# A change to a kernel

A Trainium2 kernel in raw Bass. Each change is traced through the code before it is run; then its result is given, and at the end why.

## The inputs

From the reference program:

~~~python
D_MODEL = 1024
BATCH = 1
SEQ = 256
DEPTH = 1
GRID_W = 64
CTX_LEN = 256
SSD_EXPAND = 2
D_INNER = SSD_EXPAND * D_MODEL
SSD_HEADDIM = 64
SSD_HEADS = D_INNER // SSD_HEADDIM
SSD_GROUPS = 4
SSD_STATE = 128
SSD_CONV = 5
SSD_CHUNK = 128
D_BC = SSD_GROUPS * SSD_STATE
D_XBC = D_INNER + 2 * D_BC
POOL_WINDOWS = (2, 4, 8, 16)
POOL_WIDTH = D_MODEL
POOL_GROUPS = len(POOL_WINDOWS)
POOL_GROUP_DIM = POOL_WIDTH // POOL_GROUPS
IN_SPLITS = (D_INNER, D_INNER + D_XBC, D_INNER + D_XBC + 2 * SSD_HEADS,
             D_INNER + D_XBC + 2 * SSD_HEADS + POOL_WIDTH)
IN_COLS = IN_SPLITS[-1] + 2 * D_MODEL
MOE_GROUPS = 4
MOE_EXPERTS_PER_GROUP = 8
MOE_EXPERTS = MOE_GROUPS * MOE_EXPERTS_PER_GROUP
MOE_TOP_K = 2
D_EXPERT = 512
MOE_BLOCK = 256
DEEPNORM_ALPHA = (2.0 * DEPTH) ** 0.25
DEEPNORM_BETA = (8.0 * DEPTH) ** -0.25
NORM_EPS = 1e-5
DEPTH_2 = 2
D_FF = 2816
GLA_HEADS = 4
GLA_DK = 64
GLA_DV = 128
GLA_QK = GLA_HEADS * GLA_DK
GLA_V = GLA_HEADS * GLA_DV
NA_KH = 8
def setup_inputs(seed=0):
    out = dict(first_inputs(seed))
    for name, value in second_inputs(seed + 1).items():
        if name != "x":
            out[name + "_2"] = value
    return out
def setup_inputs(seed=0):
    import zlib
    import numpy as np
    out = dict(_drawn_inputs(seed))
    spreads = {}
    factors = {'ctx': 3.426,
     'b_gate': 3.067,
     'conv_b': 5.387,
     'd_skip': 8.0,
     'b_router_group': 8.0,
     'b_router_expert': 3.37,
     'gla_wg2_b_2': 2.858,
     'gla_norm_g_2': 8.0,
     'mla_q_norm_g_2': 8.0,
     'mla_kv_norm_g_2': 8.0,
     'na_rpb_2': 5.151}
    for name, (base, spread) in spreads.items():
        noise = np.random.default_rng([zlib.crc32(name.encode()), seed]).standard_normal(out[name].shape)
        drawn = base * np.exp(spread * noise) if base else spread * noise
        out[name] = __import__('jax').numpy.asarray(drawn.astype(out[name].dtype))
    for name, factor in factors.items():
        out[name] = (out[name] * factor).astype(out[name].dtype)
    return out
~~~

## The kernel

This version passes the check below. Parts that the changes do not touch are left out, as marked.

~~~python
from contextlib import ExitStack
import concourse.bass as bass
from concourse import mybir
import numpy as np
F32 = mybir.dt.float32
F32R = mybir.dt.float32r
U32 = mybir.dt.uint32
ALU = mybir.AluOpType
ACT = mybir.ActivationFunctionType
AX = mybir.AxisListType
MUL, ADD, SUB, MIN, MAX = ALU.mult, ALU.add, ALU.subtract, ALU.min, ALU.max
ALPHA1 = 2.0 ** 0.25
# ... lines 13 to 64 left out
        same = (i[:, None] // (2 * h)) == (i[None, :] // (2 * h))
# ... lines 66 to 80 left out
        self.sem, self.n, self.at, self.known = sem, 0, {}, False
    def __call__(self, *name):
        self.n += 1
        self.at[name] = self.n
        return self.sem, 1
    def note(self, *name):
        self.at[name] = self.n
    def of(self, *name):
        assert not self.known or name in self.at, name
        return self.sem, self.at.get(name, 0)
# ... lines 91 to 95 left out
        self.name, self.sems, self.raws, self.plan, self.first = name, sems, raws, [], {}
# ... lines 97 to 102 left out
    def then_inc(self, sem, n):
        return self
# ... lines 105 to 107 left out
        self.e, self.K, self.seen, self.jobs, self.at, self.tick = e, K, {}, [], 0, tick
        self.enter("main")
    def wait_ge(self, sem, n):
        if n > self.seen.get(sem.name, 0):
            self.seen[sem.name] = n
            if self.e:
                self.e.wait_ge(sem, n)
# ... lines 115 to 140 left out
    def mm(self, o, w, x, start, stop, skip=False):
        if not self.e:
            return NOTHING
        if skip:
            return self.e.matmul(o, w, x, start=start, stop=stop, skip_group_check=True)
        return self.e.matmul(o, w, x, start=start, stop=stop)
# ... lines 147 to 155 left out
    def bank(self, *name, lo=None, hi=None):
        lo, hi = self.lo if lo is None else lo, self.hi if hi is None else hi
        self.bi += 1
        if self.bi >= hi or self.bi < lo:
            self.bi = lo
        return self.hold(self.bi, *name)
    def hold(self, i, *name):
        held = self.K.freed.get(self.holder[i], [])
        assert not self.K.known or self.holder[i] is None or held, self.holder[i]
        name = (self.K.now, *name)
        self.holder[i] = name
        self.K.bank_of[name] = i
        return self.K.banks[i], held
    def weights(self, name, lead, row, kt, col, cols, split, runs=False):
        K, j = self.K, self.take()
# ... lines 171 to 180 left out
        self.ring.first[name] = self.j
# ... lines 182 to 184 left out
    def tt(self, o, a, b, op):
        return self.e.tensor_tensor(o, a, b, op) if self.e else NOTHING
# ... lines 187 to 192 left out
    def stt(self, o, a, s, b, o1, o2):
        return self.e.scalar_tensor_tensor(out=o, in0=a, scalar=s, in1=b, op0=o1, op1=o2) if self.e else NOTHING
    def cp(self, o, a):
        return self.e.tensor_copy(o, a) if self.e else NOTHING
    def rec(self, x):
        return self.e.reciprocal(x, x) if self.e else NOTHING
# ... lines 199 to 204 left out
    def fill(self, o, v):
        return self.e.memset(o, v) if self.e else NOTHING
# ... lines 207 to 214 left out
        K, ring = self.K, self.ring
# ... lines 216 to 235 left out
    def act(self, o, a, f, **k):
        return self.e.activation(o, a, f, **k) if self.e else NOTHING
# ... lines 238 to 242 left out
        K, ring = self.K, self.ring
# ... lines 244 to 256 left out
class Sync(Engine):
# ... lines 258 to 261 left out
    def cst(self, key, dst, rows=128, off=0, n=None):
        n = n or dict(CST)[key]
        return self.dma(dst, self.K.dram["cst"][0:rows, COFF[key] + off:COFF[key] + off + n])
    def load(self, upto):
        K, ring = self.K, self.ring
        while self.j < min(upto, len(ring.plan)):
            j = self.j
            name, lead, row, kt, col, cols, split, runs = ring.plan[j]
            before = j - ring.depth
# ... lines 271 to 285 left out
        self.t, self.n, self.at = t, n, 0
    def get(self, *dims):
        k = 1
        for d in dims:
            k *= d
        a = self.t[:, self.at:self.at + k]
        self.at += k
        assert self.at <= self.n, (self.at, self.n)
        if len(dims) == 2:
            return a.rearrange("p (a b) -> p a b", a=dims[0])
        if len(dims) == 3:
            return a.rearrange("p (a b c) -> p a b c", a=dims[0], b=dims[1])
        return a
# ... lines 299 to 301 left out
    def view(self, kt, n, at=0):
# ... lines 303 to 308 left out
        self.name, self.lead, self.order, self.v0, self.bias, self.dst, self.half, self.base = \
# ... lines 310 to 314 left out
def prod(T, o, w, ws, x, xs, first, last, skip=False):
# ... lines 316 to 321 left out
def linear_pe(T, K, tag, name, lead, kt, c0, nt, x, n, row=0, xk=None, bg=True, per=None, after=None):
    pe = K.pe
    per = per or SLOT // kt // 128
    for a in range(0, nt, per):
# ... lines 326 to 328 left out
        if xk and a == 0:
            bs = []
# ... lines 331 to 361 left out
def tiles(P, kt, nt, bg=True, per=None):
    per = per or SLOT // kt // 128
# ... lines 364 to 373 left out
        b, held = T.bank("turned", c)
# ... lines 375 to 382 left out
        b, held = T.bank("row", c)
# ... lines 384 to 400 left out
        S.act(K.mrow[c % 2][:, :], K.ps("row", c)[:, 0:128], ACT.Copy).then_inc(*act("row", c))
# ... lines 402 to 405 left out
        c, at = job.base + s - 1, job.order[s - 1]
# ... lines 407 to 415 left out
def scaled_act(S, K, tag, k, src, n, sc, sh, tmp, waits):
# ... lines 417 to 423 left out
    for a, z, v in HALVES[n]:
        S.act(tb[:, a:z], src[:, a:z], ACT.Identity, scale=sc(k, v), bias=sh(k, v)).then_inc(*act())
    S.wait_ge(*act.last)
    S.act(K.AH[:, k * n:(k + 1) * n], tb, ACT.Copy).then_inc(*act(tag, "hi", k))
def scaled_dve(V, K, tag, k, n, tmp):
    V.wait_ge(*K.act.of(tag, "hi", k))
    V.tt(K.AL[:, k * n:(k + 1) * n], tmp[:, k % 2, 0:n], K.AH[:, k * n:(k + 1) * n].bitcast(F32),
# ... lines 431 to 446 stand in the diff
        if m == 7:
            add(7)
    return after
def residual_dve(V, K, tag, m, x, n, gate, waits):
# ... lines 451 to 454 left out
    for a, z, v in HALVES[n]:
# ... lines 456 to 493 stand in the diff
                V.ts(x[:, k, :], x[:, k, :], K.v(g, k), K.v(b, k), MUL, ADD).then_inc(*dve(tag, "normed", k))
        if k >= 2 and post:
            post(k - 2)
class Lead:
    def __init__(self, tag, mod, base, n, x, tmp):
        self.tag, self.n, self.x, self.tmp = tag, n, x, tmp
        self.sc, self.sh = lambda k, v: mod[:, base + 8 + k, v:v + 1], lambda k, v: mod[:, base + k, v:v + 1]
def lead_act(S, K, lead, norm):
    return lambda k: scaled_act(S, K, lead.tag, k, lead.x[:, k, :], lead.n, lead.sc, lead.sh, lead.tmp,
                                [K.dve.of(norm, "normed", k)])
def lead_dve(V, K, lead):
    return lambda k: scaled_dve(V, K, lead.tag, k, lead.n, lead.tmp)
# ... lines 506 to 509 left out
class Kern:
    def __init__(self, nc, dram, out, ctx):
# ... lines 512 to 518 left out
        sb = self.sb
# ... lines 520 to 532 left out
        self.X = sb("X", [128, 8, 512], F32)
# ... lines 534 to 540 stand in the diff
        self.mod2 = [sb(f"mod2{i}", [128, 72, 2], F32) for i in range(2)]
# ... lines 542 to 545 left out
        half = (2, 8)
        self.first = Job("w_ada", None, (0, 8, 2, 10, 4, 12, 6, 14), 0, self.v("b_ada", 0, 48), self.mod1, (), 0)
# ... lines 548 to 551 left out
        self.one, self.route = One(self), Route(self)
# ... lines 553 to 567 left out
    def sb(self, name, shape, dt, ctx=None):
        return (ctx or self.ctx).enter_context(self.nc.sbuf_tensor(name, shape, dt))
    def v(self, key, i=0, n=1):
        return self.vec[:, VOFF[key] + i:VOFF[key] + i + n]
# ... lines 572 to 574 left out
    def ps(self, *name):
        return self.banks[self.bank_of.get((self.now, *name), 0)]
    def free(self, tick, *name):
        name = (self.now, *name)
        held = [h for h in self.freed.get(name, []) if h[0] is not tick.sem]
        self.freed[name] = held + [tick.last]
# ... lines 581 to 585 left out
def setup_sp(D, K):
    D.dma(K.vec[:, :], K.dram["vec"]).then_inc(K.loaded["first"], 16)
    D.cst("ident", K.ident[:, :]).then_inc(K.loaded["first"], 16)
    D.load(NSLOT)
# ... lines 590 to 597 stand in the diff
    for i, key in enumerate(("c", "cc", "c2", "cc2")):
        S.act(K.CS[:, :, i], K.v(key, 0, 8), ACT.Silu).then_inc(*K.act("cs"))
def setup_dve(V, K):
    dve, q = K.dve, K.quarters[:, :]
    V.fill(K.CS[:, :, :], 0.0).then_inc(*dve("cs zero"))
    V.wait_ge(K.loaded["first"], 32)
# ... lines 604 to 606 left out
    for key, n in (("b_ada", 1), ("ada_b", 2)):
# ... lines 608 to 615 left out
class One:
    def __init__(self, K):
        self.ctx = ExitStack()
        NAR = 19900
        A = Arena(K.sb("ar1", [128, NAR], F32, self.ctx), NAR)
# ... lines 621 to 626 left out
        self.tmp = A.get(2, 512)
# ... lines 628 to 630 left out
        A.at = base
# ... lines 632 to 634 left out
        A.at = base
# ... lines 636 to 640 left out
        self.sil, self.sq = [A.get(256) for _ in range(2)], [A.get(256) for _ in range(2)]
        self.rz, self.merged = A.get(256), A.get(8, 256)
# ... lines 643 to 647 left out
        self.XL = K.X[:, :, 256:512]
# ... lines 649 to 660 left out
    for key, dst in (("triu", o.triu), ("tril", o.tril)):
# ... lines 662 to 669 left out
    b, held = T.bank("tok")
# ... lines 671 to 686 left out
def xbc_act(S, K):
    o, pe, dve, act = K.one, K.pe, K.dve, K.act
    S.wait_ge(K.loaded["x"], 32)
    S.jobs = [K.first]
# ... lines 691 to 694 left out
    S.jobs = [K.later, K.ada2[0]]
    for _ in tiles(S, 8, 1):
# ... lines 697 to 702 left out
        S.act(o.e1[0:32, 0:256], o.acs[0:32, 0:256], ACT.Exp, bias=o.acs[0:32, 255:256],
              scale=-1.0).then_inc(*act("tail"))
        S.act(o.e1[32:64, 0:256], o.acs[32:64, 0:256], ACT.Exp, bias=o.acs[32:64, 0:1],
              scale=-1.0).then_inc(*act("tail"))
# ... lines 707 to 717 left out
    for name, m in conv_tiles(S):
# ... lines 719 to 734 left out
        S.act(a[:, sl, :], p[:, sl, 0:256], ACT.Identity, scale=K.v("conv_w", m),
              bias=K.v("conv_b", m)).then_inc(*act("tap", m))
# ... lines 737 to 742 left out
    V.jobs = [K.first]
# ... lines 744 to 747 left out
    V.jobs = [K.later, K.ada2[0]]
# ... lines 749 to 800 left out
def ssd_pe(T, K):
# ... lines 802 to 804 left out
        b, held = T.bank(*key)
# ... lines 806 to 832 left out
    for g in range(4):
# ... lines 834 to 855 left out
        T.hi = 6
        for r in range(8 + LAG):
            n = 16 * g + 2 * r
            if r < 8:
                bs = []
# ... lines 861 to 873 left out
        T.hi = 8
# ... lines 875 to 972 left out
def merge_pe(T, K):
# ... lines 974 to 977 left out
    T.hi = 7
    ssq, held = T.hold(7, "ssq")
    for w in held:
# ... lines 981 to 992 stand in the diff
    for g in range(4):
# ... lines 994 to 1011 left out
def merge_act(S, K):
    o, pe, dve, act, pool = K.one, K.pe, K.dve, K.act, K.pool
    meet(S, K, "ssd end")
    for m in tiles(S, 8, 8):
        S.wait_ge(*pe.of("u", m))
        S.act(o.u[:, m, :], K.ps("u", m)[:, 0:256], ACT.Copy).then_inc(*act("u"))
        K.free(act, "u", m)
    for m in tiles(S, 8, 16):
# ... lines 1020 to 1025 left out
        S.wait_ge(*dve.of("yz", m))
        if m > 1:
# ... lines 1028 to 1039 stand in the diff
    for m in tiles(S, 16, 8):
        pass
# ... lines 1042 to 1044 left out
    for m in range(8):
        S.wait_ge(*dve.of("yp", m))
        S.act(o.v8.hi[:, m, :], o.yp[:, m, :], ACT.Copy).then_inc(*act("v8", m))
    def merged_split(m):
        S.wait_ge(*pool.of("merged", m))
        S.act(o.vm.hi[:, m, :], o.merged[:, m, :], ACT.Copy).then_inc(*act("vm", m))
# ... lines 1051 to 1058 left out
    act.note("out1 end")
def merge_dve(V, K):
    o, pe, dve, act, pool = K.one, K.pe, K.dve, K.act, K.pool
    meet(V, K, "ssd end")
    for m in tiles(V, 8, 8):
        pass
# ... lines 1065 to 1079 stand in the diff
        K.free(dve, "ya", m)
    for g in range(4):
# ... lines 1082 to 1108 left out
def merge_pool(G, K):
# ... lines 1110 to 1116 left out
    def then(r):
        r.then_inc(*pool())
        G.wait_ge(*pool.last)
# ... lines 1120 to 1164 left out
    G.ts(o.XL, o.XL, ALPHA1, None, MUL).then_inc(*pool("x1"))
    pool.note("out1 end")
# ... lines 1167 to 1175 stand in the diff
        self.oh, self.ex = A.get(2, 4), A.get(2, 4)
        self.key, self.les, self.o1, self.o2, self.le2, self.t8, self.u8 = (A.get(2, 8) for _ in range(7))
        self.pos, self.cnt = A.get(2, 32), A.get(4)
        self.flag = K.sb("flag", [128, 3], mybir.dt.int32, self.ctx)
        self.XL = K.X[:, :, 256:512]
# ... lines 1181 to 1197 left out
def route_pe(T, K):
# ... lines 1199 to 1203 left out
        b, held = T.bank("logits", j)
# ... lines 1205 to 1211 left out
    b, held = T.bank("pos")
# ... lines 1213 to 1218 left out
    T.mm(b[:, 64:96], K.ones[:, 0:128], o.MK[:, 1, :], False, True).then_inc(*pe("pos"))
    pe.note("route end")
def route_act(S, K):
    o, dve, act, mod = K.route, K.dve, K.act, K.mod1
    meet(S, K, "out1 end")
    def post(k):
# ... lines 1225 to 1231 stand in the diff
    S.act(o.w0, o.w0, ACT.Exp).then_inc(*act("second"))
    act.note("route end")
# ... lines 1234 to 1240 stand in the diff
        K.free(dve, "logits", j)
    V.wait_ge(K.loaded["router"], 128)
    def then(r, *name):
        r.then_inc(*dve(*name))
        V.wait_ge(*dve.last)
# ... lines 1246 to 1305 left out
        P.seen = {}
# ... lines 1307 to 1314 left out
    P.seen = seen
class Every:
    def __init__(self, K):
        ctx = ExitStack()
        NAR = 9600
        A = Arena(K.sb("ar_all", [128, NAR], F32, ctx), NAR)
# ... lines 1321 to 1333 left out
def every_pe(T, K):
    o, r, pe, dve, act = K.every, K.route, K.pe, K.dve, K.act
    early_landed(T, K)
    T.lo, T.hi, T.holder = 0, 4, [None] * 8
# ... lines 1338 to 1341 left out
        b, held = T.bank("wbc", e)
# ... lines 1343 to 1352 left out
        for half in range(2):
# ... lines 1354 to 1364 left out
    for e in range(32):
        for p in range(2):
# ... lines 1367 to 1370 left out
            bs = []
# ... lines 1372 to 1393 left out
    T.lo, T.hi, T.holder = 0, 8, [None] * 8
# ... lines 1395 to 1477 left out
        NAR = 2100
        A = Arena(K.sb("ar_some", [128, NAR], F32, ctx), NAR)
# ... lines 1480 to 1511 left out
    T.lo, T.hi, T.holder = 0, 4, [None] * 8
    def bank(*name):
        b, held = T.bank(*name)
        for w in held:
            T.wait_ge(*w)
        return b
# ... lines 1518 to 1593 left out
    T.lo, T.hi, T.holder = 0, 8, [None] * 8
# ... lines 1595 to 1720 left out
        NAR = 1762
        A = Arena(K.sb("ar_few", [128, NAR], F32, ctx), NAR)
# ... lines 1723 to 1748 left out
def few_pe(T, K):
    o, r, pe, dve, act = K.few, K.route, K.pe, K.dve, K.act
    T.holder = [None] * 8
    def bank(i, *name):
        b, held = T.hold(i, *name)
        for w in held:
            T.wait_ge(*w)
        return b
# ... lines 1757 to 1782 left out
    for what, e in few_steps():
# ... lines 1784 to 1824 left out
        elif what == "down":
            T.wait_ge(*dve.of("hid", e))
            bs = [bank(2 + half, "ye", e, half) for half in range(2)]
# ... lines 1828 to 1840 left out
    T.holder = [None] * 8
def few_act(S, K):
# ... lines 1843 to 1859 left out
    for what, e in few_steps():
# ... lines 1861 to 1874 left out
        elif what == "down":
# ... lines 1876 to 1878 left out
            for half in range(2):
                S.wait_ge(*pe.of("ye", e, half))
                S.act(o.YE.hi[:, 512 * half:512 * half + 512], K.ps("ye", e, half)[:, :], ACT.Copy,
                      scale=o.wsum[:, e:e + 1]).then_inc(*act("ye", e, half))
# ... lines 1883 to 1952 left out
    T.holder = [None] * 8
    for i in range(4):
        T.hold(4 + i, "moe", i)
    T.bi = 4
    after = mean_pe(T, K, "out2", o.XL, 256, bank=3)
# ... lines 1958 to 1961 left out
def after_act(S, K):
# ... lines 1963 to 1965 left out
    def half(k, s, v, i):
        if k > 1:
            S.wait_ge(*dve.of("f1i0h", v, k - 2))
        tb = K.tmp2[:, i, :]
        S.act(tb, K.X[:, k, s:s + 256], ACT.Identity, scale=m2[:, 8 + k, v:v + 1],
              bias=m2[:, k, v:v + 1]).then_inc(*act())
        S.wait_ge(*act.last)
        S.act(K.AH[:, k * 512 + s:k * 512 + s + 256], tb, ACT.Copy).then_inc(*act("f1i0h", "hi", k))
        act.note("f1i0h", v, k)
    def post(k):
        S.wait_ge(*dve.of("out2", "normed", k))
        half(k, 256, 0, 2 + k % 2)
# ... lines 1978 to 1984 stand in the diff
    V.enter("rest")
    V.wait_ge(*K.pool.of("x2"))
    for m in range(8):
        V.stt(o.XL[:, m, :], K.ps("moe", m // 2)[:, 256 * (m % 2):256 * (m % 2) + 256], mod[:, 40 + m, 0:1],
              o.XL[:, m, :], MUL, ADD).then_inc(*dve("out2", "x", m))
        K.free(dve, "moe", m // 2)
    def half(k, s, v, i):
        at = slice(k * 512 + s, k * 512 + s + 256)
        V.wait_ge(*act.of("f1i0h", v, k))
        V.tt(K.AL[:, at], K.tmp2[:, i, :], K.AH[:, at].bitcast(F32), SUB).then_inc(*dve("f1i0h", "lo", k))
        dve.note("f1i0h", v, k)
# ... lines 1996 to 2002 stand in the diff
    lead_pool(G, K, "f1i0h", K.X)
    K.pool.note("lead end")
class Ffn:
    def __init__(self, K, l, win, wout, base, n, prev, nxt):
        ctx = ExitStack()
# ... lines 2008 to 2016 stand in the diff
        self.lead = nxt and Lead(*nxt, self.X, self.tmp)
        self.passes = ((0, 12, f"{self.tag}d0"), (12, 10, f"{self.tag}d1"))
        ctx.close()
def ffn_pe(T, K, f, job=None):
    pe, dve, act, n, tag = K.pe, K.dve, K.act, f.n, f.tag
    ready = row_ready(K, tag + "h")
    for first, cnt, down in f.passes:
        for m0 in range(first, first + cnt, 2):
            j, w = T.weights(f.win, f.l, 0, 8, m0 * 128, 256, True)
            cut_taken(T, K, j)
            bs = []
# ... lines 2028 to 2050 left out
        linear_pe(T, K, down, f.wout, f.l, cnt, 0, 8, f.B, n, row=first * 128, bg=False,
                  after=mean_pe(T, K, down, f.X, n) if first else None)
# ... lines 2053 to 2057 left out
def ffn_act(S, K, f, job=None):
    pe, dve, act, n, tag = K.pe, K.dve, K.act, f.n, f.tag
    meet(S, K, f.prev)
    for first, cnt, down in f.passes:
        for m in range(first, first + cnt):
# ... lines 2063 to 2072 left out
            if first:
                S.wait_ge(*pe.of(f.passes[0][2]))
            S.act(f.B.hi[:, m - first, 0:n], f.pr[:, i, 0:n], ACT.Copy).then_inc(*act(tag, "hi", m))
        for m in tiles(S, cnt, 8, bg=False):
            pass
# ... lines 2078 to 2084 stand in the diff
    meet(V, K, f.prev)
    for first, cnt, down in f.passes:
        for m in range(first, first + cnt):
# ... lines 2088 to 2098 left out
            V.tt(f.B.lo[:, m - first, 0:n], f.pr[:, i, 0:n], f.B.hi[:, m - first, 0:n].bitcast(F32),
                 SUB).then_inc(*dve(tag, "lo", m))
        for m in tiles(V, cnt, 8, bg=False):
# ... lines 2102 to 2108 stand in the diff
    if f.lead:
        lead_pool(G, K, f.lead.tag, f.X)
# ... lines 2111 to 2115 left out
        for tt in range(4):
# ... lines 2117 to 2129 left out
        for tt in range(4):
# ... lines 2131 to 2137 left out
class Even:
    def __init__(self, K):
        ctx = ExitStack()
        NAR = 19900
        A = Arena(K.sb("ar3", [128, NAR], F32, ctx), NAR)
        self.oT = A.get(4, 512)
        base = A.at
        self.qT, self.kT, self.vt, self.r = A.get(2, 512), A.get(2, 512), A.get(4, 512), A.get(4, 512)
        self.bs = [A.get(2, 512) for _ in range(2)]
# ... lines 2147 to 2153 left out
        A.at = att_at
# ... lines 2155 to 2158 left out
        A.at = glam_at
        self.cq = A.get(3, 512)
# ... lines 2161 to 2167 stand in the diff
        self.v2, self.oM = A.get(4, 512), A.get(4, 512)
        self.cos, self.sin, self.rsw = A.get(256), A.get(256), A.get(64)
        self.P, self.PT = [A.get(512) for _ in range(3)], [A.get(4, 128) for _ in range(2)]
# ... lines 2171 to 2177 stand in the diff
        self.states = [(d, n, tt) for d, order in ((0, (0, 1, 2)), (1, (1, 0, 3))) for n, tt in enumerate(order)]
        self.levels = [(lv, d) for lv in range(7) for d in range(2)]
# ... lines 2180 to 2193 left out
    for key, dst in (("cos", o.cos), ("sin", o.sin), ("rsw", o.rsw)):
        D.cst(key, dst).then_inc(K.loaded["rope"], 16)
def gla_pe(T, K):
    o, pe, dve, act, pool = K.even, K.pe, K.dve, K.act, K.pool
    def bank(*name):
        b, held = T.bank(*name)
        for w in held:
            T.wait_ge(*w)
        return b
# ... lines 2203 to 2222 left out
    for n, (d, at, tt) in enumerate(o.states):
# ... lines 2224 to 2234 left out
    def pairs(n, k, q):
        for tp in range(2):
            bs = [bank("att", n, p, tp) for p in range(2)]
# ... lines 2238 to 2254 left out
    def read(hd):
        ft, p = hd // 2, hd % 2
        b = bank("read", hd)
        for tt in range(4):
            s = slice(tt * 128, tt * 128 + 128)
            inter = [(d, o.before[d][tt]) for d in range(2) if tt in o.before[d]]
            r = T.mm(b[:, s], o.vt[:, tt, hd * 128:hd * 128 + 128], o.ATT[p][tt // 2][:, (tt % 2) * 2 + ft, :], True,
                     not inter)
            for x, (d, n) in enumerate(inter):
# ... lines 2264 to 2279 stand in the diff
    meet(S, K, "f1i0 end")
# ... lines 2281 to 2286 left out
    for m in tiles(S, 8, 2, bg=False):
        S.wait_ge(*pe.of("gq", m))
        S.act(o.qT[:, m, :], K.ps("gq", m)[:, :], ACT.Copy, scale=0.125).then_inc(*act("gq"))
        K.free(act, "gq", m)
    for m in tiles(S, 8, 1):
        S.wait_ge(*pe.of("glr", m))
        S.act(o.lr[0:32], K.ps("glr", m)[0:32, :], ACT.Copy).then_inc(*act("glr"))
# ... lines 2294 to 2311 left out
    def decayed(n):
        d, at, tt = o.states[n]
        s, last = slice(tt * 128, tt * 128 + 128), tt * 128 + (127 if d == 0 else 0)
# ... lines 2315 to 2317 left out
        for ft in range(2):
            S.act(o.kds[n % 2][:, ft, :], o.bs[d][:, ft, s], ACT.Exp, bias=o.bs[d][:, ft, last:last + 1],
                  scale=-1.0).then_inc(*act())
# ... lines 2321 to 2342 left out
    for m in tiles(S, 8, 3, bg=False):
        S.wait_ge(*pe.of("cq", m))
        S.act(o.cq[:, m, :], K.ps("cq", m)[:, :], ACT.Copy).then_inc(*act("cq"))
        K.free(act, "cq", m)
    for hd in range(4):
        S.wait_ge(*dve.of("o", hd))
        if hd > 1:
# ... lines 2350 to 2358 stand in the diff
            for m in tiles(S, 8, 1, bg=False):
                S.wait_ge(*pe.of("ck", m))
                S.act(o.ck[:, m, :], K.ps("ck", m)[:, :], ACT.Copy).then_inc(*act("ck"))
                K.free(act, "ck", m)
        if hd == 1:
            for m in tiles(S, 8, 1, bg=False):
                S.wait_ge(*pe.of("krr", m))
                S.act(o.krr[Q, :], K.ps("krr", m)[Q, :], ACT.Copy).then_inc(*act("krr"))
                K.free(act, "krr", m)
    act.note("gla end")
def gla_dve(V, K):
    o, pe, dve, act = K.even, K.pe, K.dve, K.act
    meet(V, K, "f1i0 end")
    def then(r, *name):
        r.then_inc(*dve(*name))
        V.wait_ge(*dve.last)
    def decay(n):
        d, ft = n // 2, n % 2
        z, e1, e2, one, e3 = o.z, o.e1, o.e2, o.lp, o.KQ[0][:, 0, :]
# ... lines 2378 to 2392 left out
        for tt in range(4):
# ... lines 2394 to 2416 left out
        tt = o.states[n][2]
# ... lines 2418 to 2420 left out
    for n, (d, at, tt) in enumerate(o.states):
# ... lines 2422 to 2477 left out
    def read(hd):
# ... lines 2479 to 2496 stand in the diff
    meet(G, K, "f1i0 end")
    G.fill(o.WG[0:32], 0.0).then_inc(*pool("wg zero"))
    pool.note("gla in")
    meet(G, K, "gla in")
    for n, (lv, d) in enumerate(o.levels):
# ... lines 2502 to 2516 left out
def latent_pe(T, K):
    o, pe, dve, act = K.even, K.pe, K.dve, K.act
    def bank(*name):
        b, held = T.bank(*name)
        for w in held:
            T.wait_ge(*w)
        return b
    T.mark("latent")
    for i, nt in enumerate((1, 3)):
# ... lines 2526 to 2532 stand in the diff
    for hd in range(4):
        T.mm(bank("kn", hd)[:, :], w[:, 0, 256 * hd:256 * hd + 128], o.ck[:, 0, :], True,
             True).then_inc(*pe("kn", hd))
        b = bank("v2", hd)
        for tt in range(4):
            r = T.mm(b[:, tt * 128:tt * 128 + 128], o.ck[:, 0, tt * 128:tt * 128 + 128],
                     w[:, 0, 256 * hd + 128:256 * hd + 256], True, True)
        r.then_inc(*pe("v2", hd))
    pe.note("w", T.ring.name, j)
    for p in range(2):
        j, w = T.weights("uq", None, 0, 3, 384 * p, 384, False)
        T.wait_ge(*T.ring.landed(j))
        T.wait_ge(*dve.of("cnorm", 1))
        for hd in (2 * p, 2 * p + 1):
# ... lines 2547 to 2579 left out
    linear_pe(T, K, "eout", "ewo", None, 8, 0, 8, o.h, 512, xk=row_ready(K, "mixed"),
              after=mean_pe(T, K, "eout", K.X, 512))
    pe.note("even out")
    meet(T, K, "even out")
    norm_pe(T, K, "eout", 512, o.sq)
    pe.note("even end")
# ... lines 2586 to 2602 stand in the diff
        S.wait_ge(*pe.of("kn", hd))
        S.act(o.kn[:, hd, :], K.ps("kn", hd)[:, :], ACT.Copy).then_inc(*act("kn"))
        K.free(act, "kn", hd)
    for p in range(2):
        S.take()
        for hd in (2 * p, 2 * p + 1):
            S.wait_ge(*pe.of("qn", hd))
            S.act(o.qn[:, hd, :], K.ps("qn", hd)[:, :], ACT.Copy).then_inc(*act("qn"))
            K.free(act, "qn", hd)
            S.wait_ge(*pe.of("qr", hd))
            S.act(o.qr[Q, hd, :], K.ps("qr", hd)[Q, :], ACT.Copy).then_inc(*act("qr"))
# ... lines 2614 to 2618 left out
    for n in range(19):
        if n < 16:
# ... lines 2621 to 2625 left out
            S.act(o.P[i][:, 0:nk], K.ps("msc", n)[:, 0:nk], ACT.Exp, bias=o.st[:, 4 * i:4 * i + 1],
                  scale=192.0 ** -0.5, accum_out=o.st[:, 4 * i + 1:4 * i + 2]).then_inc(*act("mexp", n))
            K.free(act, "msc", n)
        S.step()
        if n >= 3:
            hd, qt, nk = o.work[n - 3]
            S.wait_ge(*pe.of("mval", n - 3))
            S.act(o.oM[:, hd, qt * 128:qt * 128 + 128], K.ps("mval", n - 3)[:, 0:128],
                  ACT.Copy).then_inc(*act("mval", n - 3))
# ... lines 2635 to 2638 left out
    for m in tiles(S, 8, 8):
# ... lines 2640 to 2646 stand in the diff
    meet(V, K, "gla end")
# ... lines 2648 to 2658 stand in the diff
        V.cp(o.v2[:, :, hd * 128:hd * 128 + 128],
             K.ps("v2", hd)[:, :].rearrange("p (a b) -> p a b", a=4)).then_inc(*dve("v2"))
        K.free(dve, "v2", hd)
# ... lines 2662 to 2676 left out
    for n in range(19):
# ... lines 2678 to 2694 left out
        if 1 <= n < 17:
# ... lines 2696 to 2698 left out
            then(V.rec(sm))
            then(V.ts(o.P[i][:, 0:nk], o.P[i][:, 0:nk], sm, None, MUL), "mshare", n - 1)
    for m in tiles(V, 8, 8):
        residual_dve(V, K, "eout", m, K.X, 512, lambda m, v: K.mod2[0][:, 40 + m, v:v + 1],
# ... lines 2703 to 2709 stand in the diff
    meet(G, K, "even out")
    lead_pool(G, K, "f2i0h", K.X)
    K.pool.note("even end")
class Odd:
    def __init__(self, K):
        ctx = ExitStack()
        NAR = 20044
        A = Arena(K.sb("ar4", [128, NAR], F32, ctx), NAR)
        self.TT = A.get(16, 384)
        self.qT, self.kT, self.vt = A.get(8, 256), A.get(8, 512), A.get(4, 1024)
        self.P = [A.get(512) for _ in range(3)]
        self.PT = [A.get(4, 256) for _ in range(2)]
        self.st, self.nm = A.get(12), A.get(64)
# ... lines 2723 to 2729 stand in the diff
def odd_sp(D, K):
    o = K.odd
    D.load(D.ring.first["odd"] + 5)
# ... lines 2733 to 2737 left out
    def bank(*name):
        b, held = T.bank(*name)
        for w in held:
            T.wait_ge(*w)
        return b
# ... lines 2743 to 2772 left out
def odd_act(S, K):
# ... lines 2774 to 2784 left out
    for n in range(36):
# ... lines 2786 to 2790 left out
        if n >= 4 and n % 2 == 0:
# ... lines 2792 to 2796 left out
            if n % 4 == 2:
                S.wait_ge(*act.last)
                S.wait_ge(*pe.of("nv read"))
                S.act(o.v8.hi[:, n // 4 - 1, :], o.qT[:, n // 4 - 1, :], ACT.Copy).then_inc(*act("near", "hi",
                                                                                               n // 4 - 1))
        if 2 <= n < 34:
# ... lines 2803 to 2806 left out
            S.act(o.PT[hd % 2][:, :, qt * 128:qt * 128 + 128],
                  K.ps("npt", n - 2)[:, :].rearrange("p (a b) -> p a b", a=4), ACT.Copy).then_inc(*act("npt", n - 2))
            K.free(act, "npt", n - 2)
    for m in tiles(S, 8, 8):
# ... lines 2811 to 2817 stand in the diff
    meet(V, K, "f1i1 end")
    def then(r, *name):
        r.then_inc(*dve(*name))
        V.wait_ge(*dve.last)
# ... lines 2822 to 2826 left out
    V.wait_ge(*K.pool.of("bias"))
    for n in range(36):
# ... lines 2829 to 2845 left out
        if 1 <= n < 33:
# ... lines 2847 to 2849 left out
            then(V.rec(sm))
            then(V.ts(o.P[i], o.P[i], sm, None, MUL), "nshare", n - 1)
    for m in tiles(V, 8, 8):
        residual_dve(V, K, "nout", m, o.XL, 256, lambda m, v: K.mod2[1][:, 40 + m, 0:1],
# ... lines 2854 to 2860 stand in the diff
    meet(G, K, "f1i1 end")
    G.wait_ge(K.loaded["rpb"], 32)
    for hd in range(16):
        x = o.TT[:, hd, :].rearrange("p (m c) -> p m c", m=6)
        G.tt(x, x, o.nm.unsqueeze(1).broadcast_to([128, 6, 64]), ADD).then_inc(*K.pool("bias"))
# ... lines 2866 to 2889 left out
    T.jobs = [K.first]
    T.finish(K.first)
    T.jobs = [K.later, K.ada2[0]]
# ... lines 2893 to 2898 left out
    T.jobs = [K.ada2[1]]
# ... lines 2900 to 2914 left out
    V.jobs = [K.ada2[1]]
# ... lines 2916 to 2931 left out
    S.jobs = [K.ada2[1]]
# ... lines 2933 to 2959 left out
        K = Kern(nc, dram, out, ctx)
# ... lines 2961 to 2990 left out
    I = {k: np.asarray(a) for k, a in I.items()}
# ... lines 2992 to 3043 left out
~~~

## The check

Each version is built for the chip and then run in the instruction-level simulator with its race detector on. The run must end, and the outputs must be finite and agree with the reference within bounds. A version can fail by a data race, a semaphore race, a deadlock, NaN or inf, wrong values, a read of memory that it has not written, or a refusal by the build. The simulator fills memory that was never written with NaN and refuses most reads of bytes that still belong to an earlier tile.

## Change 1, to the kernel above

~~~diff
--- before.py
+++ after.py
@@ -431,16 +431,26 @@
          SUB).then_inc(*K.dve(tag, "lo", k))
 def row_ready(K, tag):
     return lambda k: [K.act.of(tag, "hi", k), K.dve.of(tag, "lo", k)]
+def sums_pe(T, K, b, x, n, first, last):
+    w = n // 4
+    for g in range(4):
+        r = T.mm(b[32 * g:32 * g + 32, 0:w], K.onesD[:, 0:32], x[:, g * w:(g + 1) * w], first, last)
+    return r
+def spread_pe(T, K, b, x, n):
+    w = n // 4
+    for g in range(4):
+        r = T.mm(b[:, g * w:(g + 1) * w], K.pick[:, g, :], x[:, 0:w], True, True)
+    return r
 def mean_pe(T, K, tag, x, n, bank=7):
     T.hi = 7
-    mb, held = T.hold(bank, tag, "mean")
+    mb, held = T.hold(bank, tag, "sums")
     for h in held:
         T.wait_ge(*h)
     def add(m):
         T.wait_ge(*K.dve.of(tag, "x", m))
-        r = T.mm(mb[:, 0:n], K.onesD[:, :], x[:, m, :], m == 0, m == 7)
+        r = sums_pe(T, K, mb, x[:, m, :], n, m == 0, m == 7)
         if m == 7:
-            r.then_inc(*K.pe(tag, "mean"))
+            r.then_inc(*K.pe(tag, "sums"))
     def after(m):
         if m:
             add(m - 1)
@@ -456,38 +466,54 @@
         V.stt(x[:, m, a:z], K.ps(tag, m)[:, a:z], gate(m, v), x[:, m, a:z], MUL, ADD).then_inc(*dve(tag, "x", m))
     K.free(dve, tag, m)
 def norm_pe(T, K, tag, n, sq):
-    vb, held = T.hold(6, tag, "var")
+    act, dve, pe = K.act, K.dve, K.pe
+    mb, held = T.hold(6, tag, "mean")
+    for h in held:
+        T.wait_ge(*h)
+    T.wait_ge(*act.of(tag, "mean row"))
+    spread_pe(T, K, mb, K.stat, n).then_inc(*pe(tag, "mean"))
+    vb, held = T.hold(7, tag, "var")
     for h in held:
         T.wait_ge(*h)
     for k in range(8):
-        T.wait_ge(*K.act.of(tag, "sq", k))
-        r = T.mm(vb[:, 0:n], K.onesD[:, :], sq[:, k, :], k == 0, k == 7)
-    r.then_inc(*K.pe(tag, "var"))
+        T.wait_ge(*act.of(tag, "sq", k))
+        r = sums_pe(T, K, vb, sq[:, k, :], n, k == 0, k == 7)
+    r.then_inc(*pe(tag, "var"))
+    rb, held = T.hold(6, tag, "factor")
+    for h in held:
+        T.wait_ge(*h)
+    T.wait_ge(*dve.of(tag, "factor row"))
+    spread_pe(T, K, rb, K.stat, n).then_inc(*pe(tag, "factor"))
     T.hi = 8
-def norm_act(S, K, tag, x, n, eps, sq, rs, post):
+def norm_act(S, K, tag, x, n, eps, sq, post):
     pe, dve, act = K.pe, K.dve, K.act
+    row = K.stat[:, 0:n // 4]
+    S.wait_ge(*pe.of(tag, "sums"))
+    S.act(row, K.ps(tag, "sums")[:, 0:n // 4], ACT.Copy).then_inc(*act(tag, "mean row"))
+    K.free(act, tag, "sums")
     for k in range(8):
         S.wait_ge(*dve.of(tag, "centred", k))
         S.act(sq[:, k, :], x[:, k, :], ACT.Square).then_inc(*act(tag, "sq", k))
     S.wait_ge(*pe.of(tag, "var"))
-    S.wait_ge(*act.last)
-    S.act(rs, K.ps(tag, "var")[:, 0:n], ACT.Sqrt, bias=K.eps[:, eps:eps + 1]).then_inc(*act(tag, "root"))
+    S.act(row, K.ps(tag, "var")[:, 0:n // 4], ACT.Sqrt, bias=K.eps[:, eps:eps + 1]).then_inc(*act(tag, "root"))
     K.free(act, tag, "var")
     for k in range(8):
         post(k)
-def norm_dve(V, K, tag, x, n, rs, pre, post):
+def norm_dve(V, K, tag, x, n, pre, post):
     pe, dve, act = K.pe, K.dve, K.act
     V.wait_ge(*pe.of(tag, "mean"))
     for k in range(8):
         V.tt(x[:, k, :], x[:, k, :], K.ps(tag, "mean")[:, 0:n], SUB).then_inc(*dve(tag, "centred", k))
     K.free(dve, tag, "mean")
     V.wait_ge(*act.of(tag, "root"))
+    V.rec(K.stat[:, 0:n // 4]).then_inc(*dve(tag, "factor row"))
     V.wait_ge(*dve.last)
-    V.rec(rs).then_inc(*dve())
-    V.wait_ge(*dve.last)
+    V.wait_ge(*pe.of(tag, "factor"))
     for k in range(10):
         if k < 8:
-            V.tt(x[:, k, :], x[:, k, :], rs, MUL).then_inc(*dve(tag, "normed", k))
+            V.tt(x[:, k, :], x[:, k, :], K.ps(tag, "factor")[:, 0:n], MUL).then_inc(*dve(tag, "normed", k))
+            if k == 7:
+                K.free(dve, tag, "factor")
             if pre:
                 V.wait_ge(*dve.last)
                 g, b = pre
@@ -534,7 +560,9 @@
         self.A = Split(self.AH, self.AL)
         self.vec = sb("vec", [128, NVEC], F32)
         self.ident = sb("ident", [128, 128], F32)
-        self.onesD = sb("onesD", [128, 128], F32)
+        self.onesD = sb("onesD", [128, 32], F32)
+        self.pick = sb("pick", [128, 4, 128], F32)
+        self.stat = sb("stat", [128, 128], F32)
         self.ones = sb("ones", [128, 256], F32)
         self.eps = sb("eps", [128, 2], F32)
         self.mod1 = sb("mod1", [128, 48, 2], F32)
@@ -590,8 +618,13 @@
     D.dma(K.X[:, :, 256:512], K.dram["xT"].rearrange("(k p) n -> p k n", p=128)).then_inc(K.loaded["x"], 16)
     D.dma(K.X[:, :, 0:256], K.dram["ctxT"].rearrange("(k p) n -> p k n", p=128)).then_inc(K.loaded["x"], 16)
 def setup_pool(G, K):
-    for t, v in ((K.onesD[:, :], 1.0 / 1024), (K.ones[:, :], 1.0), (K.eps[:, 0:1], 1e-5), (K.eps[:, 1:2], 1e-6)):
+    for t, v in ((K.onesD[:, :], 1.0 / 1024), (K.ones[:, :], 1.0), (K.eps[:, 0:1], 1e-5), (K.eps[:, 1:2], 1e-6),
+                 (K.pick[:, :, :], 0.0)):
         G.fill(t, v).then_inc(*K.pool("constants"))
+    G.wait_ge(*K.pool.last)
+    for g in range(4):
+        G.fill(K.pick[32 * g:32 * g + 1, g, :], 1.0).then_inc(*K.pool("constants"))
+        G.wait_ge(*K.pool.last)
 def setup_act(S, K):
     S.wait_ge(K.loaded["first"], 32)
     S.wait_ge(*K.dve.of("cs zero"))
@@ -981,12 +1014,17 @@
         T.wait_ge(*w)
     def square_sum(m):
         T.wait_ge(*act.of("ysq", m))
-        T.mm(ssq[:, 0:256], K.onesD[:, :], o.sq[m % 2], m == 0, m == 15).then_inc(*pe("ssq", m))
+        sums_pe(T, K, ssq, o.sq[m % 2], 256, m == 0, m == 15).then_inc(*pe("ssq", m))
     linear_pe(T, K, "z", "w_in", None, 8, 0, 16, o.hl, 256, after=lambda m: square_sum(m - 1) if m else None)
     square_sum(15)
     T.hi = 8
     linear_pe(T, K, "mgate", "w_in", None, 8, 6208, 16, o.hl, 256)
     pe.note("h1 read")
+    b, held = T.bank("rz")
+    for w in held:
+        T.wait_ge(*w)
+    T.wait_ge(*dve.of("rz row"))
+    spread_pe(T, K, b, K.stat, 256).then_inc(*pe("rz"))
     linear_pe(T, K, "ya", "w_branch_a", None, 16, 0, 8, o.yv, 256,
               xk=lambda k: [act.of("yv", k), dve.of("yv", k)])
     pe.note("yv read")
@@ -1028,12 +1066,15 @@
             S.wait_ge(*pe.of("ssq", m - 2))
         S.act(o.sq[i], o.xsL[:, m, :], ACT.Square).then_inc(*act("ysq", m))
     S.wait_ge(*pe.of("ssq", 15))
-    S.act(o.rz, K.ps("ssq")[:, 0:256], ACT.Sqrt, bias=K.eps[:, 0:1], scale=0.5).then_inc(*act("rz"))
+    S.act(K.stat[:, 0:64], K.ps("ssq")[:, 0:64], ACT.Sqrt, bias=K.eps[:, 0:1], scale=0.5).then_inc(*act("rz root"))
     K.free(act, "ssq")
     for m in tiles(S, 8, 16):
         S.wait_ge(*pe.of("mgate", m))
         S.act(o.gates[:, m, :], K.ps("mgate", m)[:, 0:256], ACT.Sigmoid, bias=K.v("b_gate", m)).then_inc(*act("gates"))
         K.free(act, "mgate", m)
+    S.wait_ge(*pe.of("rz"))
+    S.act(o.rz, K.ps("rz")[:, 0:256], ACT.Copy).then_inc(*act("rz"))
+    K.free(act, "rz")
     S.wait_ge(*pe.of("h1 read"))
     for m in range(16):
         S.act(o.yv.hi[:, m, :], o.xsL[:, m, :], ACT.Copy, scale=K.v("ng", m)).then_inc(*act("yv", m))
@@ -1065,15 +1106,15 @@
     for m in tiles(V, 8, 16):
         V.wait_ge(*act.of("zsilu", m))
         V.tt(o.xsL[:, m, :], o.xsL[:, m, :], o.sil[m % 2], MUL).then_inc(*dve("yz", m))
-    V.wait_ge(*act.of("rz"))
-    V.rec(o.rz).then_inc(*dve("rz"))
+    V.wait_ge(*act.of("rz root"))
+    V.rec(K.stat[:, 0:64]).then_inc(*dve("rz row"))
     for m in tiles(V, 8, 16):
         pass
     for m in range(16):
         V.wait_ge(*act.of("yv", m))
         V.stt(o.yv.lo[:, m, :], o.xsL[:, m, :], K.v("ng", m), o.yv.hi[:, m, :].bitcast(F32), MUL,
               SUB).then_inc(*dve("yv", m))
-    V.wait_ge(*dve.of("rz"))
+    V.wait_ge(*act.of("rz"))
     for m in tiles(V, 16, 8):
         V.wait_ge(*pe.of("ya", m))
         V.tt(o.merged[:, m, :], K.ps("ya", m)[:, 0:256], o.rz, MUL).then_inc(*dve("ya", m))
@@ -1167,9 +1208,9 @@
 class Route:
     def __init__(self, K):
         self.ctx = ExitStack()
-        NAR = 3200
+        NAR = 2944
         A = Arena(K.sb("ar2", [128, NAR], F32, self.ctx), NAR)
-        self.sq, self.rs, self.h32 = K.X[:, :, 0:256], A.get(256), A.get(8, 256)
+        self.sq, self.h32 = K.X[:, :, 0:256], A.get(8, 256)
         self.wr, self.br, self.iota, self.bsel = A.get(8, 36), A.get(36), A.get(8), A.get(128)
         self.lg, self.WT, self.MK = A.get(2, 36), A.get(2, 32), A.get(2, 32)
         self.mx, self.m1, self.m2, self.km, self.sm, self.w0, self.w1 = (A.get(2, 1) for _ in range(7))
@@ -1225,7 +1266,7 @@
         S.wait_ge(*dve.of("out1", "normed", k))
         S.act(o.h32[:, k, :], o.XL[:, k, :], ACT.Identity, scale=mod[:, 32 + k, 0:1],
               bias=mod[:, 24 + k, 0:1]).then_inc(*act("h32", k))
-    norm_act(S, K, "out1", o.XL, 256, 0, o.sq, o.rs, post)
+    norm_act(S, K, "out1", o.XL, 256, 0, o.sq, post)
     S.wait_ge(*dve.of("group"))
     S.act(o.ex, o.ex, ACT.Exp).then_inc(*act("group"))
     S.wait_ge(*dve.of("second"))
@@ -1234,7 +1275,7 @@
 def route_dve(V, K):
     o, pe, dve, act = K.route, K.pe, K.dve, K.act
     meet(V, K, "out1 end")
-    norm_dve(V, K, "out1", o.XL, 256, o.rs, ("ln1g", "ln1b"), None)
+    norm_dve(V, K, "out1", o.XL, 256, ("ln1g", "ln1b"), None)
     for j in range(2):
         V.wait_ge(*pe.of("logits", j))
         V.cp(o.lg[:, j, :], K.ps("logits", j)[:, 0:36]).then_inc(*dve())
@@ -1978,7 +2019,7 @@
     for k in range(8):
         half(k, 0, 1, k % 2)
     S.cut(1)
-    norm_act(S, K, "out2", o.XL, 256, 0, o.h32, o.rs, post)
+    norm_act(S, K, "out2", o.XL, 256, 0, o.h32, post)
     act.note("lead end")
 def after_dve(V, K):
     o, dve, act, mod = K.route, K.dve, K.act, K.mod1
@@ -1996,7 +2037,7 @@
     for k in range(8):
         half(k, 0, 1, k % 2)
     V.cut(1)
-    norm_dve(V, K, "out2", o.XL, 256, o.rs, ("ln2g", "ln2b"), lambda k: half(k, 256, 0, 2 + k % 2))
+    norm_dve(V, K, "out2", o.XL, 256, ("ln2g", "ln2b"), lambda k: half(k, 256, 0, 2 + k % 2))
     dve.note("lead end")
 def after_pool(G, K):
     G.enter("rest")
@@ -2008,9 +2049,9 @@
         self.l, self.win, self.wout, self.base, self.n, self.prev = l, win, wout, base, n, prev
         self.tag = f"{win}{l}"
         self.B = Split(*(K.sb(f"{q}{self.tag}", [128, 12, 512], F32R, ctx) for q in ("BH", "BL")))
-        NAR = 7680
+        NAR = 7168
         A = Arena(K.sb(f"ar{self.tag}", [128, NAR], F32, ctx), NAR)
-        self.sq, self.rs, self.tmp = A.get(8, 512)[:, :, 0:n], A.get(512)[:, 0:n], A.get(2, 512)
+        self.sq, self.tmp = A.get(8, 512)[:, :, 0:n], A.get(2, 512)
         self.sg, self.pr = A.get(2, 512), A.get(2, 512)
         self.X, self.h = K.X[:, :, 512 - n:512], K.A.view(8, n)
         self.gate = lambda m, v: K.mod2[l][:, base + 16 + m, v:v + 1]
@@ -2078,7 +2119,7 @@
     if job:
         S.finish(job)
     d = f.passes[1][2]
-    norm_act(S, K, d, f.X, n, 1, f.sq, f.rs, lead_act(S, K, f.lead, d) if f.lead else lambda k: None)
+    norm_act(S, K, d, f.X, n, 1, f.sq, lead_act(S, K, f.lead, d) if f.lead else lambda k: None)
     act.note(tag + " end")
 def ffn_dve(V, K, f, job=None):
     pe, dve, act, n, tag = K.pe, K.dve, K.act, f.n, f.tag
@@ -2102,7 +2143,7 @@
             residual_dve(V, K, down, m, f.X, n, f.gate, [K.pool.of(tag + "h", "x", 7)])
     if job:
         V.finish(job)
-    norm_dve(V, K, f.passes[1][2], f.X, n, f.rs, None, lead_dve(V, K, f.lead) if f.lead else None)
+    norm_dve(V, K, f.passes[1][2], f.X, n, None, lead_dve(V, K, f.lead) if f.lead else None)
     dve.note(tag + " end")
 def ffn_pool(G, K, f):
     meet(G, K, f.prev)
@@ -2161,7 +2202,8 @@
         mla_at = A.at
         A.at = base + 1024
         self.ck, self.krr = A.get(1, 512), A.get(512)
-        self.sqs, self.rss = [self.bs[0][:, i, :] for i in range(2)], [self.bs[1][:, i, :] for i in range(2)]
+        self.sqs, self.rss = [self.bs[0][:, i, :] for i in range(2)], [self.bs[1][:, 0, 128 * i:128 * i + 128]
+                                                                          for i in range(4)]
         A.at = base + 2048
         self.qn, self.qr, self.kn = A.get(4, 512), A.get(4, 512), A.get(4, 512)
         A.at = mla_at
@@ -2171,7 +2213,7 @@
         self.st = A.get(12)
         self.xs = [self.qr[Q, i, 256:512] for i in range(4)] + [self.krr[Q, 256:512]]
         A.at = 0
-        self.sq, self.rs, self.tmp = A.get(8, 512), A.get(512), A.get(2, 512)
+        self.sq, self.tmp = A.get(8, 512), A.get(2, 512)
         self.h = K.A.view(8, 512)
         self.lead = Lead("f2i0h", K.mod2[0], 48, 512, K.X, self.tmp)
         self.before = [{1: 0, 2: 1, 3: 2}, {0: 0, 3: 1, 2: 2}]
@@ -2264,16 +2306,22 @@
                 r = T.mm(b[:, s], o.ST[d][n][64 * p:64 * p + 64, ft, :], o.KQ[d][64 * p:64 * p + 64, ft, s], False,
                          x == len(inter) - 1)
         r.then_inc(*pe("read", hd))
+    def factor(hd):
+        T.wait_ge(*dve.of("ofactor row", hd))
+        spread_pe(T, K, bank("ofactor", hd), o.rss[hd], 512).then_inc(*pe("ofactor", hd))
     read(0)
     for hd in range(4):
         if hd < 3:
             read(hd + 1)
         T.wait_ge(*act.of("osq", hd))
-        T.mm(bank("omean", hd)[:, :], K.onesD[:, :], o.sqs[hd % 2], True, True).then_inc(*pe("omean", hd))
+        sums_pe(T, K, bank("omean", hd), o.sqs[hd % 2], 512, True, True).then_inc(*pe("omean", hd))
         if hd == 0:
             linear_pe(T, K, "ck", "ewi", None, 8, 1952, 1, o.h, 512, bg=False)
         if hd == 1:
             linear_pe(T, K, "krr", "ewi", None, 8, 2016, 1, o.h, 512, bg=False)
+        if hd:
+            factor(hd - 1)
+    factor(3)
     pe.note("gla end")
 def gla_act(S, K):
     o, pe, dve, act, pool = K.even, K.pe, K.dve, K.act, K.pool
@@ -2350,9 +2398,7 @@
             S.wait_ge(*pe.of("omean", hd - 2))
         S.act(o.sqs[hd % 2], o.oT[:, hd, :], ACT.Square).then_inc(*act("osq", hd))
         S.wait_ge(*pe.of("omean", hd))
-        if hd > 1:
-            S.wait_ge(*dve.of("onorm", hd - 2))
-        S.act(o.rss[hd % 2], K.ps("omean", hd)[:, :], ACT.Sqrt, bias=K.eps[:, 1:2],
+        S.act(o.rss[hd], K.ps("omean", hd)[:, 0:128], ACT.Sqrt, bias=K.eps[:, 1:2],
               scale=8.0).then_inc(*act("oroot", hd))
         K.free(act, "omean", hd)
         if hd == 0:
@@ -2479,18 +2525,23 @@
         V.wait_ge(*pe.of("read", hd))
         V.cp(o.oT[:, hd, :], K.ps("read", hd)[:, :]).then_inc(*dve("o", hd))
         K.free(dve, "read", hd)
+    def onorm(hd):
+        V.wait_ge(*pe.of("ofactor", hd))
+        then(V.stt(o.oT[:, hd, :], o.oT[:, hd, :], K.v("gng"), K.ps("ofactor", hd)[:, :], MUL, MUL))
+        K.free(dve, "ofactor", hd)
+        then(V.tt(o.oT[:, hd, :], o.oT[:, hd, :], o.r[:, hd, :], MUL))
     read(0)
     for hd in range(4):
         if hd < 3:
             read(hd + 1)
-        rs = o.rss[hd % 2]
         V.wait_ge(*act.of("oroot", hd))
-        then(V.rec(rs))
-        then(V.stt(o.oT[:, hd, :], o.oT[:, hd, :], K.v("gng"), rs, MUL, MUL), "onorm", hd)
-        then(V.tt(o.oT[:, hd, :], o.oT[:, hd, :], o.r[:, hd, :], MUL))
+        V.rec(o.rss[hd]).then_inc(*dve("ofactor row", hd))
         if hd < 2:
             for m in tiles(V, 8, 1, bg=False):
                 pass
+        if hd:
+            onorm(hd - 1)
+    onorm(3)
     dve.note("gla end")
 def gla_pool(G, K):
     o, dve, act, pool = K.even, K.dve, K.act, K.pool
@@ -2526,7 +2577,14 @@
         b = bank("cmean", i)
         for m in range(nt):
             T.wait_ge(*act.of("csq", i, m))
-            T.mm(b[:, :], K.onesD[:, :], o.P[1], m == 0, m == nt - 1).then_inc(*pe("cmean", i, m))
+            r = sums_pe(T, K, b, o.v2[:, i + m, :], 512, m == 0, m == nt - 1)
+        r.then_inc(*pe("cmean", i))
+    def factor(i):
+        b = bank("cfactor", i)
+        T.wait_ge(*dve.of("cfactor row", i))
+        spread_pe(T, K, b, o.P[0][:, 128 * i:128 * i + 128], 512).then_inc(*pe("cfactor", i))
+    factor(0)
+    factor(1)
     j, w = T.weights("ukv", None, 0, 1, 0, 1024, False)
     T.wait_ge(*T.ring.landed(j))
     T.wait_ge(*dve.of("cnorm", 0))
@@ -2586,17 +2644,13 @@
 def latent_act(S, K):
     o, pe, dve, act = K.even, K.pe, K.dve, K.act
     meet(S, K, "gla end")
-    before = None
-    for i, (x, nt, w) in enumerate(((o.ck, 1, 8.0), (o.cq, 3, 1024.0 / 384))):
+    for i, (x, nt) in enumerate(((o.ck, 1), (o.cq, 3))):
         for m in range(nt):
-            if before:
-                S.wait_ge(*pe.of(*before))
-            before = ("cmean", i, m)
-            S.act(o.P[1], x[:, m, :], ACT.Square).then_inc(*act("csq", i, m))
-        S.wait_ge(*pe.of("cmean", i, nt - 1))
-        if i:
-            S.wait_ge(*dve.of("cnorm", 0))
-        S.act(o.P[0], K.ps("cmean", i)[:, :], ACT.Sqrt, bias=K.eps[:, 1:2], scale=w).then_inc(*act("croot", i))
+            S.act(o.v2[:, i + m, :], x[:, m, :], ACT.Square).then_inc(*act("csq", i, m))
+    for i, w in enumerate((8.0, 1024.0 / 384)):
+        S.wait_ge(*pe.of("cmean", i))
+        S.act(o.P[0][:, 128 * i:128 * i + 128], K.ps("cmean", i)[:, 0:128], ACT.Sqrt, bias=K.eps[:, 1:2],
+              scale=w).then_inc(*act("croot", i))
         K.free(act, "cmean", i)
     S.take()
     for hd in range(4):
@@ -2640,7 +2694,7 @@
         pass
     act.note("even out")
     meet(S, K, "even out")
-    norm_act(S, K, "eout", K.X, 512, 1, o.sq, o.rs, lead_act(S, K, o.lead, "eout"))
+    norm_act(S, K, "eout", K.X, 512, 1, o.sq, lead_act(S, K, o.lead, "eout"))
     act.note("even end")
 def latent_dve(V, K):
     o, pe, dve, act = K.even, K.pe, K.dve, K.act
@@ -2648,11 +2702,14 @@
     def then(r, *name):
         r.then_inc(*dve(*name))
         V.wait_ge(*dve.last)
+    for i in range(2):
+        V.wait_ge(*act.of("croot", i))
+        then(V.rec(o.P[0][:, 128 * i:128 * i + 128]), "cfactor row", i)
     for i, (x, nt, key) in enumerate(((o.ck, 1, "kvng"), (o.cq, 3, "qng"))):
-        V.wait_ge(*act.of("croot", i))
-        then(V.rec(o.P[0]))
+        V.wait_ge(*pe.of("cfactor", i))
         for m in range(nt):
-            then(V.stt(x[:, m, :], x[:, m, :], K.v(key, m), o.P[0], MUL, MUL), "cnorm", i)
+            then(V.stt(x[:, m, :], x[:, m, :], K.v(key, m), K.ps("cfactor", i)[:, :], MUL, MUL), "cnorm", i)
+        K.free(dve, "cfactor", i)
     V.take()
     for hd in range(4):
         V.wait_ge(*pe.of("v2", hd))
@@ -2703,7 +2760,7 @@
                      [K.pool.of("evenh", "x", 7)])
     dve.note("even out")
     meet(V, K, "even out")
-    norm_dve(V, K, "eout", K.X, 512, o.rs, None, lead_dve(V, K, o.lead))
+    norm_dve(V, K, "eout", K.X, 512, None, lead_dve(V, K, o.lead))
     dve.note("even end")
 def latent_pool(G, K):
     K.pool.note("even out")
@@ -2723,7 +2780,7 @@
         self.h, self.v8 = K.A.view(8, 512), K.A.view(8, 256)
         self.hl = self.h.late(256)
         A.at = 0
-        self.sq, self.rs, self.tmp = A.get(8, 256), A.get(256), A.get(2, 512)
+        self.sq, self.tmp = A.get(8, 256), A.get(2, 512)
         self.XL = K.X[:, :, 256:512]
         self.lead = Lead("f2i1h", K.mod2[1], 48, 256, self.XL, self.tmp)
         ctx.close()
@@ -2811,7 +2868,7 @@
         pass
     act.note("odd out")
     meet(S, K, "odd out")
-    norm_act(S, K, "nout", o.XL, 256, 1, o.sq, o.rs, lead_act(S, K, o.lead, "nout"))
+    norm_act(S, K, "nout", o.XL, 256, 1, o.sq, lead_act(S, K, o.lead, "nout"))
     act.note("odd end")
 def odd_dve(V, K):
     o, pe, dve, act = K.odd, K.pe, K.dve, K.act
@@ -2854,7 +2911,7 @@
                      [K.pool.of("oddh", "x", 7)])
     dve.note("odd out")
     meet(V, K, "odd out")
-    norm_dve(V, K, "nout", o.XL, 256, o.rs, None, lead_dve(V, K, o.lead))
+    norm_dve(V, K, "nout", o.XL, 256, None, lead_dve(V, K, o.lead))
     dve.note("odd end")
 def odd_pool(G, K):
     o = K.odd
~~~

### Trace

1. Hunks in order.
- `sums_pe`: four matmuls, out `b[32g:32g+32, 0:w]`, `onesD[:, 0:32]`, `w = n//4`. `spread_pe`: four matmuls, out `b[:, g*w:(g+1)*w]`, `pick[:, g, :]`. `mean_pe` holds its bank as "sums".
- `norm_pe`: bank 6 "mean", bank 7 "var", bank 6 "factor". `norm_act` and `norm_dve` use `K.stat` and the PSUM factor in place of `rs`.
- `onesD` becomes [128,32]; new `pick` [128,4,128], `stat` [128,128]; `setup_pool` fills `pick`.
- `merge_*`: "ssq" in quadrants, tick "rz root", "rz row", new bank "rz".
- `Route`, `Ffn`, `Even`, `Odd`: `rs` dropped, NAR 2944 and 7168, `rss` four [128,128] slices.
- `gla_*`: banks "ofactor", `onorm` one head late; the wait on "onorm" is removed.
- - `latent_*`: squares go to `o.v2[:, i+m, :]`, roots to `o.P[0][:, 128*i:128*i+128]`, banks "cfactor".

2. Arithmetic, n=512, w=128. Quadrant g receives the mean of tokens 128g..128g+127 on all 32 partitions. `pick[32g, g, :] = 1`, elsewhere 0, so `spread_pe` copies row 32g to 128 partitions at columns 128g onward. All 128 rows of `stat[:, 0:w]` are written by the ACT copy, so the zero weights meet finite values. For n=256, w=64, and the same holds.

3. Accumulation bits. Four groups share bank 7, each with `first` at m=0. The Trainium skill, PSUM, states that a first matmul clears the bits of the bank only on the quadrants it writes, so groups in different quadrants are independent. M=32 at partitions 0, 32, 64, 96 writes one quadrant each. `spread_pe` uses start and stop together on disjoint columns; only bits are cleared, the data of earlier columns stays. Whether the group check, bypassed by `skip_group_check`, objects to four open groups in one bank, the Trainium skill does not say.

4. Legality. Output start partitions 0/32/64/96 are the column tile positions that the Trainium skill, "TensorE: Matmul & The Clock Gate", lists; all four use row tile 0, and matmuls complete in program order, so the single increment on g=3 covers g=0..2. `V.tt(x, x, PSUM)` and `V.stt(..., PSUM)` take one PSUM tensor each. The GpSimd fills start at partitions 0, 32, 64, 96 in SBUF, with `G.wait_ge(*K.pool.last)` after the zero fill and after each; "constants" names the last tick.

5. Norm banks. Bank 7: "sums" is read by ACT, then `K.free(act, tag, "sums")`; `T.hold(7, tag, "var")` waits for it. Bank 6: "mean" is read by eight DVE subtractions, freed after k=7; `T.hold(6, tag, "factor")` waits. "factor" is freed at k==7 right after the last PSUM read. With `bank=3` for "out2", bank 7's holder is ("moe", 3), freed in the loop by `K.free(dve, "moe", m // 2)` at m=6, 7; bank 6 is ("moe", 2), likewise freed.

6. `K.stat` inside one norm. ACT writes the mean row; PE reads after "mean row". ACT overwrites with Sqrt after `pe.of(tag, "var")`, a later PE tick than "mean". The removed `S.wait_ge(*act.last)` is covered since PE waited "mean row" and each "sq" before "var". DVE `rec` waits "root"; PE waits "factor row". The next norm's ACT write waits its "sums", a PE tick later than the earlier "factor". The DVE multiplies overwrite `x` that ACT squared: "root" is later than all "sq" ticks, and `V.wait_ge(*dve.last)` covers the centring writes.

7. Deadlock in the norm? PE: "mean row" (ACT needs only "sums"), then "sq" k (ACT needs "centred", DVE needs "mean", already issued), then "factor row" (DVE needs "root", ACT needs "var"). ACT's `post(k)` waits "normed", which needs "factor", and PE needs nothing further from ACT. The chain is acyclic.

8. Merge. "ssq" sits in bank 7, freed by ACT after the root. PE after "mgate" takes `T.bank("rz")`, whose holder is an "mgate" bank freed in ACT's loop, and waits "rz row". DVE gives that before its empty `tiles` loop, needing only "rz root". ACT waits "rz", copies to `o.rz`, frees, then does "yv". DVE waits `act.of("rz")` before reading `o.rz`. The name "rz" on ACT now belongs to the copy alone. The later "out1" write to `stat` waits "sums", after PE "rz". Background jobs stepped inside `tiles` are left out.

9. GLA. `rss` lies in `bs[1][:, 0, :]`, inside the bytes formerly used; each hd has its own slice, so the dropped "onorm" wait guarded a reuse that is gone. Order for hd=1: PE read(2), "osq" 1, omean 1, krr, factor(0) waits "ofactor row" 0, given by DVE in trip 0. DVE trip 1: read(2), rec 1, `onorm(0)` waits "ofactor" 0. PE's krr takes a bank first. Allocation order: read0, read1, omean0, ck, read2, omean1, krr, ofactor0 fill eight banks; then read3 reuses read0, omean2 read1, ofactor1 omean0, omean3 ck, ofactor2 read2, ofactor3 omean1, all freed earlier without dependence on the new tick. DVE trip 2 begins with read(3), issued by PE before omean2. `onorm(hd)` overwrites `oT` squared by ACT: DVE waited "oroot" hd, later than "osq" hd. `onorm` ends with `then`, so "gla end" notes the last tick. ACT's Sqrt waits "omean" hd, which waited "osq" hd.

10. Latent. Squares: i=0 uses `v2[:, 0]`; i=1 uses slots 1, 2, 3; no overlap, so the `before` waits are unneeded. `v2` is allocated after `A.at = mla_at`, beyond `cq` and beside `P`, whose slot 1 held the squares before; earlier GLA use of that region ends at `meet(S, K, "gla end")`. DVE later writes `v2` columns across all four slots after `pe.of("v2", hd)`, later than "cmean" 1, itself after "csq" (1,2). DVE overwrites `ck` and `cq` after "croot", later than every "csq". ACT's Exp later writes `P[0]`; ACT waited `pe.of("kn", hd)`, later than both "cfactor" ticks, which followed the `rec`. PE factor(0) needs "cfactor row" 0, needing "croot" 0, needing only "cmean" 0. No cycle.

11. Space. Persistent: `onesD` falls 384 B, `pick` adds 2048 B, `stat` 512 B: net +2176 B per partition. Route falls 1024 B, Ffn 2048 B; `ar1`, `ar3`, `ar4` keep their size. Ffn count: 4096+1024+1024+1024 = 7168, matching NAR. The allocation list is left out, so the total cannot be formed. Route dropped 256 from both sides.

12. Weighing. No fault follows from the printed lines. The riskiest new access is ACT's Sqrt overwriting `K.stat` that PE read for the mean, closed by `S.wait_ge(*pe.of(tag, "var"))`. Remaining doubt lies in the group check's handling of four quadrant groups per bank and in the 2176 B growth. A pass is expected.

Verdict before the run: it passes the check (chance of passing: 66 in 100).

### Result

The version passed the check. It also gave the right result on a Trainium2 chip.

## Why change 1 passed

A near version failed with a data race:

~~~text
PsumBankConflict: PSUM bank conflict (core 0): PE WRITE(ps3) and the earlier PE WRITE(ps3) both use PSUM bank 3, partitions 0-31, and nothing orders them: the earlier instruction is PE instruction #3003 and engine PE is only synchronized with PE instructions through #2858. PSUM collision: two Tensor Engine matmuls from different row tiles (stationary operands at SBUF partitions 0 and 32, tiling mode 32x128) write the same PSUM bank quadrant (partitions 0-127 and 0-127) without ordering. The PE array runs different row tiles of one tiling mode concurrently; on trn2 this is NRT error 1004 (PSUM_COLLISION) at 4 or more fp32 columns per matmul and silently wrong sums at 1-2 columns.
[cut]
~~~

From that version to this one:

~~~diff
--- before.py
+++ after.py
@@ -440,5 +440,5 @@
     w = n // 4
     for g in range(4):
-        r = T.mm(b[:, g * w:(g + 1) * w], K.pick[32 * g:32 * g + 32, :], x[32 * g:32 * g + 32, 0:w], True, True)
+        r = T.mm(b[:, g * w:(g + 1) * w], K.pick[:, g, :], x[:, 0:w], True, True)
     return r
 def mean_pe(T, K, tag, x, n, bank=7):
@@ -562,5 +562,5 @@
         self.ident = sb("ident", [128, 128], F32)
         self.onesD = sb("onesD", [128, 32], F32)
-        self.pick = sb("pick", [128, 128], F32)
+        self.pick = sb("pick", [128, 4, 128], F32)
         self.stat = sb("stat", [128, 128], F32)
         self.ones = sb("ones", [128, 256], F32)
@@ -620,9 +620,9 @@
 def setup_pool(G, K):
     for t, v in ((K.onesD[:, :], 1.0 / 1024), (K.ones[:, :], 1.0), (K.eps[:, 0:1], 1e-5), (K.eps[:, 1:2], 1e-6),
-                 (K.pick[:, :], 0.0)):
+                 (K.pick[:, :, :], 0.0)):
         G.fill(t, v).then_inc(*K.pool("constants"))
     G.wait_ge(*K.pool.last)
     for g in range(4):
-        G.fill(K.pick[32 * g:32 * g + 1, :], 1.0).then_inc(*K.pool("constants"))
+        G.fill(K.pick[32 * g:32 * g + 1, g, :], 1.0).then_inc(*K.pool("constants"))
         G.wait_ge(*K.pool.last)
 def setup_act(S, K):
~~~

The weakest place is `spread_pe`, whose four matmuls write one PSUM bank on all 128 partitions, back to back with no wait between them. Here the operands are `K.pick[:, g, :]` and `x[:, 0:w]`: both start at partition 0 and span 128 rows, so no row tiling arises. Row 32g is selected by data, through the zero fill of `pick` [128, 4, 128] and `G.fill(K.pick[32 * g:32 * g + 1, g, :], 1.0)`.

The near version sliced `K.pick[32 * g:32 * g + 32, :]` and `x[32 * g:32 * g + 32, 0:w]`. Its message names "stationary operands at SBUF partitions 0 and 32, tiling mode 32x128" writing partitions 0-127 of bank 3 unordered, which matches g=0 and g=1 of that loop; which call of `spread_pe` is not named. The rule comes from the message and from the Trainium skill, PSUM: different row tiles may not use one bank at once and software must order them, while different column tiles may, on disjoint partitions. That second half covers `sums_pe`, whose outputs `b[32 * g:32 * g + 32, 0:w]` are separate quadrants fed from `K.onesD[:, 0:32]` at partition 0. No chip run of the near version is shown (not run).

The trace in hindsight. One detail is false, without effect on the verdict: step 10 puts `v2` "beside `P`", but `oM`, `cos`, `sin` and `rsw` are allocated between them. Steps 3 and 4 carried most weight, but "all four use row tile 0" was said of the `sums_pe` outputs; the row-tile test was never put to `spread_pe`, where the near version broke. Step 2 read the full-height `pick` only as arithmetic.

Step 9's bank order assumed a plain rotation over eight banks, and while step 10's placement of `v2` right after `cq` is printed, which earlier buffers share those bytes depends on `glam_at`, set in left-out `Even` lines; step 8 left background jobs out. The result settles both doubts of step 12: the check accepted four quadrant groups in one bank and the net growth of 2048 + 512 − 384 = 2176 B.

To carry over. When a change makes several matmuls write the same bank and quadrant, check the start partition and row count of each one's operands: 32-row slices at different starts are different row tiles and, in one tiling mode, need a wait, an explicit drain, separate banks or quadrants, or operands that all start at one partition as here, even on disjoint columns.
